# A change to a kernel

A Trainium2 kernel in raw Bass. Each change is traced through the code before it is run; then its result is given, and at the end why.

## The inputs

From the reference program:

~~~python
D_MODEL = 1024
BATCH = 1
SEQ = 512
DEPTH = 2
CTX_LEN = 256
GRID_W = 64
N_EVEN = (DEPTH + 1) // 2
N_ODD = DEPTH // 2
N_MOD = 9
D_FF = 2816
FFN_RES = 0.5
EPS = 1e-6
Q_BLOCK = 128
ROPE_THETA = 10000.0
CONV_CH = 512
CONV_K = 31
MLA_HEADS = 8
MLA_NOPE = 64
MLA_ROPE = 32
MLA_V = 64
Q_LORA = 384
KV_LORA = 256
MLA_SCALE = (MLA_NOPE + MLA_ROPE) ** -0.5
GQA_HEADS = 8
GQA_KV_HEADS = 2
GQA_GROUP = GQA_HEADS // GQA_KV_HEADS
GQA_HD = 64
GQA_SCALE = GQA_HD ** -0.5
FNET_GROUPS = 4
FNET_CH = 128
EVEN_IN = 2 * CONV_CH + Q_LORA + KV_LORA + MLA_ROPE
EVEN_MIX = CONV_CH + MLA_HEADS * MLA_V
ODD_Q = GQA_HEADS * GQA_HD
ODD_KV = GQA_KV_HEADS * GQA_HD
ODD_F = FNET_GROUPS * FNET_CH
ODD_IN = ODD_Q + 2 * ODD_KV + ODD_F
ODD_MIX = ODD_Q + ODD_F
kernel_name = 'hybrid_conv_mla_gqa_fnet_diffusion_trunk'
_drawn_inputs = setup_inputs
def setup_inputs(seed: int = 0) -> dict:
    key = jax.random.key(seed)
    keys = jax.random.split(key, 32)
    ks = iter([keys[i] for i in range(32)])
    D = D_MODEL
    def nrm(shape, scale):
        return jax.random.normal(next(ks), shape, jnp.float32) * scale
    def gain(shape):
        return 1.0 + nrm(shape, 0.02)
    return {
        'x': nrm((BATCH, SEQ, D), 1.0),
        'c': nrm((BATCH, D), 1.0),
        'ctx': nrm((BATCH, CTX_LEN, D), 1.0),
        'c_ctx': nrm((D,), 1.0),
        'w_mod': nrm((DEPTH, D, N_MOD * D), 0.5 * D ** -0.5),
        'b_mod': nrm((DEPTH, N_MOD * D), 0.02),
        'g_pre': gain((DEPTH, 3, D)),
        'g_post': gain((DEPTH, 3, D)),
        'ffn_w_gate': nrm((DEPTH, 2, D, D_FF), D ** -0.5),
        'ffn_w_up': nrm((DEPTH, 2, D, D_FF), D ** -0.5),
        'ffn_w_down': nrm((DEPTH, 2, D_FF, D), D_FF ** -0.5),
        'ev_w_in': nrm((N_EVEN, D, EVEN_IN), D ** -0.5),
        'ev_conv_w': nrm((N_EVEN, CONV_K, CONV_CH), CONV_K ** -0.5),
        'ev_conv_b': nrm((N_EVEN, CONV_CH), 0.02),
        'ev_ln_g': gain((N_EVEN, CONV_CH)),
        'ev_ln_b': nrm((N_EVEN, CONV_CH), 0.02),
        'ev_g_cq': gain((N_EVEN, Q_LORA)),
        'ev_w_uq': nrm((N_EVEN, Q_LORA, MLA_HEADS * (MLA_NOPE + MLA_ROPE)), Q_LORA ** -0.5),
        'ev_g_ckv': gain((N_EVEN, KV_LORA)),
        'ev_w_ukv': nrm((N_EVEN, KV_LORA, MLA_HEADS * (MLA_NOPE + MLA_V)), KV_LORA ** -0.5),
        'ev_w_out': nrm((N_EVEN, EVEN_MIX, D), EVEN_MIX ** -0.5),
        'od_w_in': nrm((N_ODD, D, ODD_IN), D ** -0.5),
        'od_g_qn': gain((N_ODD, GQA_HD)),
        'od_g_kn': gain((N_ODD, GQA_HD)),
        'od_w_out': nrm((N_ODD, ODD_MIX, D), ODD_MIX ** -0.5),
    }
def setup_inputs(seed=0):
    import zlib
    import numpy as np
    out = dict(_drawn_inputs(seed))
    spreads = {}
    factors = {'g_pre': 4.832,
     'g_post': 5.656,
     'ev_conv_b': 5.846,
     'ev_ln_g': 8.0,
     'ev_ln_b': 8.0,
     'ev_g_cq': 8.0,
     'ev_g_ckv': 8.0,
     'od_g_qn': 8.0,
     'od_g_kn': 8.0}
    for name, (base, spread) in spreads.items():
        noise = np.random.default_rng([zlib.crc32(name.encode()), seed]).standard_normal(out[name].shape)
        drawn = base * np.exp(spread * noise) if base else spread * noise
        out[name] = __import__('jax').numpy.asarray(drawn.astype(out[name].dtype))
    for name, factor in factors.items():
        out[name] = (out[name] * factor).astype(out[name].dtype)
    return out
~~~

## The kernel

This version passes the check below. Parts that the changes do not touch are left out, as marked.

~~~python
from contextlib import ExitStack
import numpy as np
import concourse.bass as bass
from concourse import mybir
F32 = mybir.dt.float32
F32R = mybir.dt.float32r
ACT = mybir.ActivationFunctionType
ALU = mybir.AluOpType
AX_X = mybir.AxisListType.X
P = 128
D = 1024
KD = D // P
CTX, SEQ = 256, 512
TOK = CTX + SEQ
# ... lines 15 to 23 left out
ALL, XONLY = (SEG_C, SEG_X), (SEG_X,)
CONV_CH, CONV_K = 512, 31
KC = CONV_CH // P
HALO = CONV_K // 2
GAPPED = CTX + HALO + SEQ
PADDED = GAPPED + 2 * HALO
HEADS, NOPE, ROPE, VD = 8, 64, 32, 64
# ... lines 31 to 34 left out
GQA_HEADS, GQA_KV, HD = 8, 2, 64
# ... lines 36 to 45 left out
V_GPRE, V_GPOST, V_C, V_CCTX, V_CONVB, V_LNG, V_LNB, V_GCQ = 0, 48, 96, 104, 112, 116, 120, 124
# ... lines 47 to 69 left out
    for at, v in ((C_N1024, -0.5 / D), (C_N384, -0.5 / Q_LORA), (C_N256, -0.5 / KV_LORA),
                  (C_M512, 1.0 / CONV_CH), (C_N512, -0.5 / CONV_CH)):
# ... lines 72 to 91 left out
def trunk(nc, x_in, c_in, ctx_in, c_ctx_in, w_mod, b_mod, g_pre, g_post, w_gate, w_up, w_down,
# ... lines 93 to 100 left out
    def sem(name):
        if name not in names:
            names[name] = ctx.enter_context(nc.semaphore(name))
        return names[name]
    with ctx:
# ... lines 106 to 108 left out
        sq = sb(ctx, "sq", [P, 2, TOK])
# ... lines 110 to 177 left out
        ps = ctx.enter_context(nc.psum_tensor("ps", [P, 8 * 512], F32))
        def tile(bank, c0=0, n=TOK, r0=0, r1=P):
            return ps[r0:r1, bank * 512 + 256 + c0:bank * 512 + 256 + c0 + n]
# ... lines 181 to 183 left out
        w_hi, w_lo, w_done = sem("w_hi"), sem("w_lo"), sem("w_done")
# ... lines 185 to 191 left out
        def known(i):
            return isinstance(i, int)
# ... lines 194 to 206 left out
        y_zero, y_done, y_sq, y_acc, y_sum, y_t = (sem(n) for n in ("y_zero", "y_done", "y_sq", "y_acc", "y_sum", "y_t"))
        n_ln, n_r0, n_r2, n_b, n_rstd = (sem(n) for n in ("n_ln", "n_r0", "n_r2", "n_b", "n_rstd"))
        silu_done, hid_f, hid_hi, hid_lo, down_done = (sem(n) for n in ("silu_done", "hid_f", "hid_hi", "hid_lo", "down_done"))
# ... lines 210 to 218 left out
        def _(sp):
# ... lines 220 to 309 left out
                sp.wait_ge(sem("o_lo"), 4)
# ... lines 311 to 341 left out
        def _(pool):
            def load_mod(i, c, layer, unit, k):
# ... lines 344 to 349 left out
                pool.dma_start(mod_raw[:, c % MOD_SLOTS, :], blocks[bass.ds(b0, P, 9), :]).then_inc(
# ... lines 351 to 381 left out
            pool.wait_ge(w_done, 64)
# ... lines 383 to 391 left out
            with pool.Fori(0, 4) as i:
                for a in range(12):
# ... lines 394 to 396 left out
                    nc.gpsimd.tensor_scalar(prob[:, a % 2, 0:n], prob[:, a % 2, 0:n],
                                            small[:, 6 + a % 2:7 + a % 2], None, ALU.mult).then_inc(sem("e_pn"), 1)
# ... lines 399 to 404 left out
            with pool.Fori(0, 4) as i:
                for a in range(8):
                    pool.wait_ge(sem("o_ri"), i * 8 + (a + 1))
                    held(a)
                    nc.gpsimd.tensor_scalar(o_prob[:, a % 2, :], o_prob[:, a % 2, :],
                                            small[:, 6 + a % 2:7 + a % 2], None, ALU.mult).then_inc(sem("o_pn"), 1)
            zero_y(3, 48)
        @block.tensor
        def _(pe):
            def weight(half, c, k, width, at=0, m=P):
                return w_half[half][:, c % SLOTS, k * width + at:k * width + at + m]
            def modulate(i, c):
                pe.wait_ge(m_lo, i * 24 + (c + 1))
                k = c % 8
                if k == 0 and (not known(i) or c > 0):
# ... lines 420 to 426 left out
            def project(i, per, c, place, segs, width=P, h_ready=None, mods=(), korder=range(KD), waits=None):
                pe.wait_ge(w_lo, i * per + (c + 1))
                for at, k in enumerate(korder):
                    if h_ready is not None:
                        pe.wait_ge(h_lo, h_ready + k + 1)
                    if waits is not None:
                        waits(k)
                    for p_, (a, b_) in enumerate(PASSES):
                        for c0, n, _ in segs:
                            mm = pe.matmul(tile(place, c0, n, 0, width), weight(a, c, k, width, 0, width),
                                           h[:, k, b_, c0:c0 + n], start=(at == 0 and p_ == 0),
                                           stop=(at == KD - 1 and p_ == 2))
                    if at == 3 and mods:
                        modulate(i, mods[0])
                mm.then_inc(w_done, 1)
                if mods:
                    modulate(i, mods[1])
            def ffn(q, segs):
                b, fi = BASE[q], ffn_at[q]
                nt = KD * len(segs)
                tiles = down_tiles(segs)
                y0, d0 = y_base[q], 165 * fi
                def up(i, c, t, first, m0):
                    for j in range(4):
# ... lines 451 to 454 left out
                        project(i, 12, c + j, 2 * (j % 2), segs, h_ready=8 * q if first and j == 0 else None,
                                mods=(m0 + 2 * j, m0 + 2 * j + 1) if m0 is not None else ())
                def down(i, c, t, m0):
# ... lines 458 to 465 stand in the diff
                                               hid[:, t % 2, kk, b_, c0:c0 + n],
                                               start=(kk == 0 and p_ == 0), stop=(kk == 1 and p_ == 2))
                            if idx == nt - 1:
                                mm.then_inc(w_done, 1)
                        if idx < nt - 1:
                            mm.then_inc(down_done, 1)
                        if m0 is not None and idx % 4 == 3:
                            modulate(i, m0 + idx // 4)
                up(0, b, 0, True, 16 if q == 0 else None)
                with pe.Fori(0, 5) as i:
# ... lines 476 to 480 left out
            def add_squares(n, done, segs):
                pe.wait_ge(y_acc, done)
                for c0, w, _ in segs:
                    mm = pe.matmul(tile(0, c0, w), n1024, sum_sq[:, c0:c0 + w], start=True, stop=True)
                mm.then_inc(y_sum, 1)
            def square_x(q, segs):
                for k in range(KD):
                    pe.wait_ge(x_sq, 8 * q + k + 1)
                    for c0, w, _ in segs:
                        mm = pe.matmul(tile(2, c0, w), n1024, sq[:, k % 2, c0:c0 + w],
# ... lines 491 to 497 left out
                                          m_sum[0:r, l, j, :], idm[0:r, 0:r])
                mm.then_inc(rows_t, 1)
            def even_pair(i, e):
# ... lines 501 to 508 stand in the diff
                            for c0, n, _ in ALL:
                                mm = pe.matmul(tile(2 * hh, c0, n, 0, QK), weight(a, b + 2 * e, k, 2 * QK, hh * QK, QK),
                                               cn[:, k, b_, c0:c0 + n], start=(k == 0 and p_ == 0),
                                               stop=(k == KQ - 1 and p_ == 2))
                    mm.then_inc(sem("e_q") if hh == 0 else w_done, 1)
                for k in range(KKV):
                    for p_, (a, b_) in enumerate(PASSES):
                        for c0, n, _ in ALL:
                            mm = pe.matmul(tile(4, c0, n), weight(a, b + 2 * e + 1, k, P), cn[:, KQ + k, b_, c0:c0 + n],
                                           start=(k == 0 and p_ == 0), stop=(k == KKV - 1 and p_ == 2))
                mm.then_inc(w_done, 1)
# ... lines 520 to 523 left out
                def score(a):
# ... lines 525 to 528 left out
                    else:
                        pe.wait_ge(sem("e_exp"), pair(12, a - 1))
                    q0 = CTX + j * P if j < 4 else (j - 4) * P
                    for p_, (qa, kb) in enumerate(PASSES):
                        for c0, n, _ in (ALL if j < 4 else (SEG_C,)):
# ... lines 534 to 536 left out
                def turn(a):
                    pe.wait_ge(sem("e_pn"), pair(12, a + 1))
                    if a >= 1:
                        pe.wait_ge(sem("e_pt_lo"), pair(12, a))
                    else:
                        pe.wait_ge(sem("e_k_lo"), pair(2, 2))
                    for kt in range(6 if a % 6 < 4 else 2):
                        mm = pe.transpose(tile(4, kt * P, P), prob[:, a % 2, kt * P:(kt + 1) * P], idm)
                    mm.then_inc(sem("e_tr"), 1)
                def values(hh, context):
# ... lines 547 to 553 stand in the diff
                            mm = pe.matmul(bank_(7 if context else 6, n), e_vz[:, kt, a, hh * VD:hh * VD + P],
                                           pt[:, kt, b_, 0:n], start=(hh == 0 and kt == 0 and p_ == 0),
                                           stop=(hh == 1 and kt == keys - 1 and p_ == 2))
                    mm.then_inc(sem("e_pv"), 1)
                score(0)
                score(1)
                for a in range(12):
# ... lines 561 to 563 left out
                    if a % 6 == 3:
                        values(a // 6, False)
                    if a % 6 == 5:
# ... lines 567 to 579 stand in the diff
                    elif m == 1:
                        pe.wait_ge(sem("e_u"), 4)
                    else:
                        pe.wait_ge(sem("e_cf"), m - 1)
                    project(0, 4, b + 8 + m, 2 * (m % 2), ALL, width=P if m < 5 else ROPE)
                pe.wait_ge(sem("e_consts"), 32)
                for m in range(5):
                    pe.wait_ge(sem("e_csq"), m + 1)
                    at = (C_N384 if m < KQ else C_N256) - C_N384
                    for c0, n, _ in ALL:
                        mm = pe.matmul(tile(4 if m < KQ else 6, c0, n),
                                       e_mats[:, at:at + P], sq[:, m % 2, c0:c0 + n],
# ... lines 592 to 599 left out
                for j in range(6):
                    if j >= 2:
                        pe.wait_ge(sem("e_v"), j - 1)
                    for k in range(KKV):
# ... lines 604 to 609 left out
                        if j == 5:
                            mm.then_inc(w_done, 1)
# ... lines 612 to 615 left out
                with pe.Fori(0, 2) as i:
                    for e in range(2):
                        even_pair(i, e)
                for n_ in range(2):
                    for c in range(KC):
# ... lines 621 to 624 left out
                        for c0, n, _ in ALL:
                            at = (C_M512, C_N512)[n_] - C_N384
                            g0 = c0 + HALO if c0 else 0
                            src = u[:, c, g0:g0 + n] if n_ == 0 else sq[:, c % 2, c0:c0 + n]
# ... lines 629 to 631 left out
                def attn_then_conv(k):
                    if k >= 4:
                        pe.wait_ge(sem("e_o_lo"), 4)
                    else:
                        pe.wait_ge(sem("e_ln_lo"), k + 1)
                for c in range(KD):
                    if c < 2:
                        pe.wait_ge(n_rstd, N_LN + 1)
                    else:
                        pe.wait_ge(y_done, y_base[1] + c - 1)
                    project(0, 4, b + E_OUT + c, 2 * (c % 2), ALL, korder=(4, 5, 6, 7, 0, 1, 2, 3),
                            waits=attn_then_conv if c == 0 else None)
            def odd_mixer():
# ... lines 645 to 658 left out
                for g in range(4):
# ... lines 660 to 674 left out
                    for j in range(4):
# ... lines 676 to 680 left out
                        if g == 3:
                            mm.then_inc(w_done, 1)
# ... lines 683 to 690 left out
                with pe.Fori(0, 2) as i:
                    for e in range(2):
                        odd_pair(i, e)
                for c in range(KD):
                    if c < 2:
                        pe.wait_ge(sem("o_lo"), 4)
                    else:
                        pe.wait_ge(y_done, y_base[4] + c - 1)
                    project(0, 4, b + O_OUT + c, 2 * (c % 2), XONLY)
            def head_sum(m):
# ... lines 701 to 703 left out
                for c0, w, _ in (XONLY if m < 4 else ALL):
                    mm = pe.matmul(tile(6, c0, w), o_mats[:, 0, :], sq[:, m % 2, c0:c0 + w], start=True, stop=True)
# ... lines 706 to 712 left out
            def odd_pair(i, e):
                pair = lambda per, c: i * (2 * per) + (e * per + c)
                def score(a):
# ... lines 716 to 724 stand in the diff
                            keys = k_dup[:, bass.ds(i, 1), kb, c0:c0 + n].rearrange("p a c -> p (a c)")
                            mm = pe.matmul(tile(2 * (a % 2), c0, n), qz[:, hh, qa, j * P:(j + 1) * P], keys,
                                           start=(p_ == 0), stop=(p_ == 2))
# ... lines 728 to 734 stand in the diff
                def values(hh):
# ... lines 736 to 742 stand in the diff
                                           start=(hh == 0 and kt == 0 and p_ == 0),
                                           stop=(hh == 1 and kt == 5 and p_ == 2))
                    mm.then_inc(sem("o_pv"), 1)
# ... lines 746 to 802 left out
        def _(act):
            copy = lambda dst, src: nc.scalar.activation(dst, src, ACT.Copy)
            def split(i, per, c):
                act.wait_ge(w_loaded[c % RAWS], i * (8 * per) + 16 * (c // RAWS + 1))
                if not known(i) or i * per + c >= SLOTS:
                    act.wait_ge(w_done, i * per + (c - SLOTS + 1))
                copy(w_half[0][:, c % SLOTS, :], raw[:, c % RAWS, :]).then_inc(w_hi, 1)
# ... lines 810 to 828 left out
            def square_x(q, segs):
                c0, n = places(segs)
                for k in range(KD):
# ... lines 832 to 834 left out
                    nc.scalar.activation(sq[:, k % 2, c0:c0 + n], x[:, k, c0:c0 + n], ACT.Square).then_inc(x_sq, 1)
            def pre(q, segs):
                c0, n = places(segs)
                norm(N_PRE[q], tile(2, c0, n), t[:, 0, c0:c0 + n], t[:, 1, c0:c0 + n], x_sum, 8 * q + KD)
                for k in range(KD):
                    act.wait_ge(h_t, 8 * q + k + 1)
                    for c0_, n_, j in segs:
                        ins = nc.scalar.activation(h[:, k, 0, c0_:c0_ + n_], t[:, k % 2, c0_:c0_ + n_], ACT.Identity,
                                                   bias=mod[:, q, 0, k, j:j + 1])
                    ins.then_inc(h_hi, 1)
            def square_y(q, k, segs, n_tiles):
                c0, n = places(segs)
                act.wait_ge(y_done, y_end[q] - n_tiles * (KD - 1 - k))
                if k >= 2:
                    act.wait_ge(y_acc, 8 * q + k - 1)
                nc.scalar.activation(sq[:, k % 2, c0:c0 + n], y[:, k, c0:c0 + n], ACT.Square).then_inc(y_sq, 1)
# ... lines 851 to 853 left out
            def ffn(q, segs):
                b, fi = BASE[q], ffn_at[q]
                c0, n = places(segs)
                def up(i, c, t_, m0):
                    for j in range(4):
# ... lines 859 to 865 left out
                        if j % 2 == 0:
                            act.wait_ge(w_done, i * 12 + (c + j + 1))
                            act.wait_ge(hid_f, i * 4 + f)
                            nc.scalar.activation(sq[:, 0, c0:c0 + n], tile(0, c0, n), ACT.Silu).then_inc(silu_done, 1)
                        else:
                            act.wait_ge(hid_f, i * 4 + (f + 1))
                            copy(hid[:, t_ % 2, j // 2, 0, c0:c0 + n], sq[:, 1, c0:c0 + n]).then_inc(hid_hi, 1)
                def down(i, c, m0):
# ... lines 874 to 879 left out
                    split(i, 12, c + 4)
                up(0, b, 0, 16 if q == 0 else None)
                with act.Fori(0, 5) as i:
# ... lines 883 to 886 left out
                if q != 5:
                    split(0, 12, b + 64 + 3)
                for k in range(KD):
                    square_y(q, k, segs, len(segs))
                if q != 5:
                    split(0, 12, b + 64 + 4)
            def even_pair(i, e):
                b = BASE[1] + E_PAIR
                pair = lambda per, c: i * (2 * per) + (e * per + c)
                split(i, 4, b + 2 * e + 3)
                for hh in range(2):
                    if hh == 0:
                        act.wait_ge(sem("e_q"), pair(1, 1))
                    else:
                        act.wait_ge(w_done, i * 4 + (b + 2 * e + 1))
                    copy(q_f[0:QK, hh, :], tile(2 * hh, 0, TOK, 0, QK)).then_inc(sem("e_qf"), 1)
                act.wait_ge(w_done, i * 4 + (b + 2 * e + 2))
                for hh in range(2):
                    copy(k_h[0:NOPE, hh, 0, :], tile(4, 0, TOK, hh * NOPE, (hh + 1) * NOPE)).then_inc(sem("e_k_hi"), 1)
                split(i, 4, b + 2 * e + 4)
# ... lines 907 to 909 left out
                for hh in range(2):
                    at = act.snap(i * 4 * VD + (2 * e + hh) * VD)
                    copy(e_vz[:, :, 0, 2 * VD * hh:2 * VD * hh + VD], v_all[:, :, bass.ds(at, VD)]).then_inc(sem("e_vz_hi"), 1)
                for s_ in range(14):
# ... lines 914 to 924 left out
                    if s_ < 12:
# ... lines 926 to 930 left out
                        nc.scalar.activation(prob[:, a % 2, 0:n], tile(2 * (a % 2), 0, n), ACT.Exp,
                                             bias=small[:, 2 + a % 2:3 + a % 2], scale=MLA_SCALE,
                                             accum_out=small[:, 4 + a % 2:5 + a % 2]).then_inc(sem("e_exp"), 1)
                at = act.snap(i * 2 + (4 + e))
                act.wait_ge(sem("e_pv"), pair(4, 4))
                for place, c0, n in ((bank_(6), CTX, SEQ), (bank_(7, CTX), 0, CTX)):
                    copy(h[:, bass.ds(at, 1), 0, c0:c0 + n].rearrange("p a c -> p (a c)"), place).then_inc(sem("e_o_hi"), 1)
# ... lines 938 to 950 stand in the diff
                    if m < 5:
                        copy(cqkv[:, m, :], tile(2 * (m % 2))).then_inc(sem("e_cf"), 1)
                    else:
                        copy(q_f[NOPE:QK, 0, :], tile(2, 0, TOK, 0, ROPE)).then_inc(sem("e_cf"), 1)
                for m in range(5):
# ... lines 956 to 958 left out
                    else:
                        act.wait_ge(sem("e_u"), 4)
                    nc.scalar.activation(sq[:, m % 2, :], cqkv[:, m, :], ACT.Square).then_inc(sem("e_csq"), 1)
# ... lines 962 to 972 left out
                split(0, 4, b + E_V + 3)
                for j in range(6):
                    if j < 5:
                        act.wait_ge(sem("e_vmm"), j + 1)
                    else:
                        act.wait_ge(w_done, b + E_V + 2)
                    copy(v_all[:, j, :], bank_(2 + j % 2)).then_inc(sem("e_v"), 1)
                split(0, 4, b + E_V + 4)
# ... lines 981 to 983 left out
                with act.Fori(0, 2) as i:
                    for e in range(2):
                        even_pair(i, e)
                for c in range(KC):
# ... lines 988 to 990 left out
                    for c0, n, _ in ALL:
                        g0 = c0 + HALO if c0 else 0
                        ins = nc.scalar.activation(sq[:, c % 2, c0:c0 + n], u[:, c, g0:g0 + n], ACT.Square)
                    ins.then_inc(sem("e_dsq"), 1)
                norm(N_LN, tile(2), prob[:, 0, :], prob[:, 1, :], sem("e_lsum"), 2 * KC)
                for c in range(KC):
                    act.wait_ge(sem("e_lt"), c + 1)
                    nc.scalar.activation(sq[:, c % 2, :], sq[:, c % 2, :], ACT.Silu, scale=vecs[:, V_LNG + c:V_LNG + c + 1],
                                         bias=vecs[:, V_LNB + c:V_LNB + c + 1]).then_inc(sem("e_act"), 1)
                    act.wait_ge(sem("e_act"), c + 1)
                    copy(h[:, c, 0, :], sq[:, c % 2, :]).then_inc(sem("e_ln_hi"), 1)
                for c in range(KD):
                    split(0, 4, b + E_OUT + c + 3)
# ... lines 1004 to 1006 left out
            def odd_mixer():
                b = BASE[4]
                act.wait_ge(x_aside, 32)
                for m in range(10):
                    split(0, 4, b + m + 3)
                    act.wait_ge(w_done, b + m + 1)
                    place = 2 * (m % 2)
                    if m < 4:
                        ins = copy(q4[:, m, :], tile(place, CTX, SEQ))
                    elif m < 6:
                        ins = copy(kv_f[:, m - 4, :], tile(place))
                    else:
                        ins = copy(f4[:, m - 6, :], tile(place, CTX, SEQ))
                    ins.then_inc(sem("o_pf"), 1)
# ... lines 1021 to 1028 left out
                split(0, 4, b + O_DFT + 3)
                for g in range(4):
# ... lines 1031 to 1041 left out
                    else:
                        act.wait_ge(w_done, b + O_DFT + 4)
                    copy(h[:, 4 + g, 0, CTX:TOK], bank_(4)).then_inc(sem("o_fn_hi"), 1)
                for c in range(1, 4):
                    split(0, 4, b + O_DFT + c + 3)
# ... lines 1047 to 1049 left out
                for g in range(GQA_KV):
                    r = slice(g * HD, (g + 1) * HD)
                    copy(k_dup[r, g, 0, :], kv_f[r, 0, :]).then_inc(sem("o_k_hi"), 1)
                act.wait_ge(sem("o_vtf"), 1)
# ... lines 1054 to 1060 stand in the diff
                        odd_pair(i, e)
                for c in range(KD):
                    split(0, 4, b + O_OUT + c + 3)
                    square_y(4, c, XONLY, 1)
            def head_square(m):
# ... lines 1066 to 1070 left out
                nc.scalar.activation(sq[:, m % 2, TOK - n:TOK], src, ACT.Square).then_inc(sem("o_qsq"), 1)
# ... lines 1072 to 1074 left out
                    act.wait_ge(n_rstd, N_Q + m)
                norm(N_Q + m, tile(6, TOK - n, n), o_prob[:, 0, TOK - n:TOK], o_prob[:, 1, TOK - n:TOK],
                     sem("o_qsum"), m + 1)
# ... lines 1078 to 1084 stand in the diff
                for s_ in range(10):
# ... lines 1086 to 1093 stand in the diff
                        a = s_
                        act.wait_ge(sem("o_nm"), pair(8, a + 1))
                        if a >= 2:
                            act.wait_ge(sem("o_tr"), pair(8, a - 1))
                        nc.scalar.activation(o_prob[:, a % 2, :], tile(2 * (a % 2)), ACT.Exp,
                                             bias=small[:, 2 + a % 2:3 + a % 2], scale=GQA_SCALE,
                                             accum_out=small[:, 4 + a % 2:5 + a % 2]).then_inc(sem("o_exp"), 1)
                act.wait_ge(sem("o_pv"), pair(2, 2))
                copy(h[:, bass.ds(at, 1), 0, CTX:TOK].rearrange("p a c -> p (a c)"), bank_(6)).then_inc(sem("o_hi"), 1)
            for c in range(3):
                split(0, 4, c)
# ... lines 1105 to 1109 left out
            for k in range(KD):
# ... lines 1111 to 1113 left out
                nc.scalar.activation(sq[:, k % 2, :], x[:, k, :], ACT.Square).then_inc(x_sq, 1)
# ... lines 1115 to 1142 left out
        def _(dve):
            tt, stt, copy = nc.vector.tensor_tensor, nc.vector.scalar_tensor_tensor, nc.vector.tensor_copy
            def f(ap):
                return ap.bitcast(F32)
            def split(i, per, c):
                dve.wait_ge(w_hi, i * per + (c + 1))
                tt(w_half[1][:, c % SLOTS, :], raw[:, c % RAWS, :], f(w_half[0][:, c % SLOTS, :]),
                   ALU.subtract).then_inc(w_lo, 1)
            def split_mod(i, c):
                dve.wait_ge(m_hi, i * 24 + (c + 1))
                tt(m_half[1][:, c % MOD_SLOTS, :], mod_raw[:, c % MOD_SLOTS, :], f(m_half[0][:, c % MOD_SLOTS, :]),
                   ALU.subtract).then_inc(m_lo, 1)
            def norm(n, src, ra, rb, out_):
                dve.wait_ge(n_r2, n + 1)
                stt(ra, src, -0.5 * EPS, ra, ALU.add, ALU.mult).then_inc(n_b, 1)
                dve.wait_ge(n_b, n + 1)
                stt(out_, ra, 1.5, rb, ALU.add, ALU.mult).then_inc(n_rstd, 1)
# ... lines 1160 to 1162 left out
            def pre(q, segs):
                c0, n = places(segs)
                norm(N_PRE[q], tile(2, c0, n), t[:, 0, c0:c0 + n], t[:, 1, c0:c0 + n], rstd[:, c0:c0 + n])
                for k in range(KD + 1):
                    if k < KD:
                        if k >= 2:
                            dve.wait_ge(h_lo, 8 * q + k - 1)
                        for c0, n, j in segs:
                            ins = stt(t[:, k % 2, c0:c0 + n], x[:, k, c0:c0 + n], coef_pre[:, q, k, j:j + 1],
                                      rstd[:, c0:c0 + n], ALU.mult, ALU.mult)
                        ins.then_inc(h_t, 1)
                    if k >= 1:
                        dve.wait_ge(h_hi, 8 * q + k)
                        for c0, n, j in segs:
                            ins = stt(h[:, k - 1, 1, c0:c0 + n], t[:, (k - 1) % 2, c0:c0 + n], mod[:, q, 0, k - 1, j:j + 1],
                                      f(h[:, k - 1, 0, c0:c0 + n]), ALU.add, ALU.subtract)
                        ins.then_inc(h_lo, 1)
            def add_square(q, k, segs):
                c0, n = places(segs)
                dve.wait_ge(y_sq, 8 * q + k + 1)
                if k == 0:
                    copy(sum_sq[:, c0:c0 + n], sq[:, 0, c0:c0 + n]).then_inc(y_acc, 1)
                else:
                    dve.wait_ge(y_acc, 8 * q + k)
                    tt(sum_sq[:, c0:c0 + n], sum_sq[:, c0:c0 + n], sq[:, k % 2, c0:c0 + n], ALU.add).then_inc(y_acc, 1)
            def post(q, segs):
                c0, n = places(segs)
                norm(N_POST[q], tile(0, c0, n), t[:, 0, c0:c0 + n], t[:, 1, c0:c0 + n], rstd[:, c0:c0 + n])
                for k in range(KD + 1):
                    if k < KD:
                        if k >= 2:
                            dve.wait_ge(x_new, 8 * (q + 1) + k - 1)
                        for c0, n, j in segs:
                            ins = stt(t[:, k % 2, c0:c0 + n], y[:, k, c0:c0 + n], coef_post[:, q, k, j:j + 1],
                                      rstd[:, c0:c0 + n], ALU.mult, ALU.mult)
                        ins.then_inc(y_t, 1)
# ... lines 1199 to 1203 left out
            def columns(layers, r, done):
                dve.wait_ge(rows_in, 32 if done == 1 else 96)
                for l in range(layers):
                    tt(m_sum[0:r, l, :, :], m_rows[0:r, l, 0:4:2, :], m_rows[0:r, l, 1:4:2, :], ALU.add).then_inc(rows_sum, 1)
                dve.wait_ge(rows_sum, 1 if done == 1 else 3)
                for l in range(layers):
                    for j in range(2):
                        ins = tt(m_sum[0:r, l, j, :], m_sum[0:r, l, j, :], m_bias[0:r, l, :], ALU.add)
                ins.then_inc(rows_full, 1)
                dve.wait_ge(rows_t, done)
                flat = mod[:, :, :, :, :].rearrange("p q a k j -> p (q a k) j")
                for l in range(layers):
                    for j in range(2):
                        ins = copy(flat[:, 72 * l:72 * l + r, j], bank_(0)[:, (l * 2 + j) * 72:(l * 2 + j) * 72 + r])
# ... lines 1218 to 1221 left out
                for j in range(2):
                    ins = stt(coef_pre[:, 0:nq, :, j], mod[:, 0:nq, 1, :, j], 1.0, gain(V_GPRE, 0, nq), ALU.add, ALU.mult)
                    if done == 2:
                        for q in range(6):
                            ins = stt(coef_post[:, q, :, j], mod[:, q, 2, :, j], 1.0 if q % 3 == 1 else 0.5,
# ... lines 1227 to 1229 left out
            def ffn(q, segs):
                b, fi = BASE[q], ffn_at[q]
                c0, n = places(segs)
                nt = KD * len(segs)
                tiles = down_tiles(segs)
                def up(i, c, t_, m0):
                    for j in range(4):
# ... lines 1237 to 1240 left out
                        if j % 2 == 1:
# ... lines 1242 to 1245 left out
                            tt(sq[:, 1, c0:c0 + n], sq[:, 0, c0:c0 + n], tile(2, c0, n), ALU.mult).then_inc(hid_f, 1)
# ... lines 1247 to 1249 left out
                def add_tile(i, c, t_, idx):
                    d, (s0, w, _), place = tiles[idx]
                    if idx < nt - 1:
                        dve.wait_ge(down_done, i * 2 * (nt - 1) + (165 * fi + t_ * (nt - 1) + idx + 1))
                    else:
                        dve.wait_ge(w_done, i * 12 + (c + 2))
                    tt(y[:, d, s0:s0 + w], y[:, d, s0:s0 + w], place, ALU.add).then_inc(y_done, 1)
# ... lines 1257 to 1283 left out
            def conv_tap(chunk, count, k):
                src = u[:, bass.ds(chunk, 1), k % CONV_K:k % CONV_K + GAPPED].rearrange("p a c -> p (a c)")
                if k == 0:
# ... lines 1287 to 1290 left out
                    copy(taps[:, 0:CONV_K], cw[:, bass.ds(chunk, 1), :].rearrange("p a k -> p (a k)")).then_inc(sem("e_tap"), 1)
                    copy(taps[:, CONV_K:CONV_K + 1], cb[:, bass.ds(chunk, 1)]).then_inc(sem("e_tap"), 1)
                    dve.wait_ge(sem("e_tap"), chunk * 2 + 2)
                    nc.vector.tensor_scalar(sum_sq[:, :], src, taps[:, 0:1], None, ALU.mult).then_inc(sem("e_conv"), 1)
                elif k < CONV_K:
                    dve.wait_ge(sem("e_conv"), count + k)
                    stt(sum_sq[:, :], src, taps[:, k:k + 1], sum_sq[:, :], ALU.mult, ALU.add).then_inc(sem("e_conv"), 1)
# ... lines 1298 to 1304 left out
            def rope(rows, q_ap, rot, tab, tmp, step, count, done):
                tt(tmp, rot, tab[rows, 1, :], ALU.mult).then_inc(step, 1)
                tt(q_ap, q_ap, tab[rows, 0, :], ALU.mult).then_inc(step, 1)
                dve.wait_ge(step, count + 2)
                tt(q_ap, q_ap, tmp, ALU.add).then_inc(done, 1)
            def even_pair(i, e):
# ... lines 1311 to 1313 left out
                split(i, 4, b + 2 * e + 3)
                r = slice(NOPE, QK)
                for hh in range(2):
                    dve.wait_ge(sem("e_k_hi"), pair(2, hh + 1))
                    tt(k_h[0:NOPE, hh, 1, :], tile(4, 0, TOK, hh * NOPE, (hh + 1) * NOPE), f(k_h[0:NOPE, hh, 0, :]),
                       ALU.subtract).then_inc(sem("e_k_lo"), 1)
                split(i, 4, b + 2 * e + 4)
                for hh in range(2):
                    dve.wait_ge(sem("e_rot"), pair(2, hh + 1))
                    rope(r, q_f[r, hh, CTX:TOK], tile(2 * hh, CTX, SEQ, NOPE, QK), e_rope, sq[r, hh, CTX:TOK],
                         sem("e_qrs"), pair(4, 2 * hh), sem("e_qr"))
                for hh in range(2):
                    dve.wait_ge(sem("e_q_hi"), pair(2, hh + 1))
                    tt(q_h[0:QK, hh, 1, :], q_f[0:QK, hh, :], f(q_h[0:QK, hh, 0, :]), ALU.subtract).then_inc(sem("e_q_lo"), 1)
                at = [dve.snap(i * 4 * VD + (2 * e + hh) * VD) for hh in range(2)]
                for hh in range(2):
                    dve.wait_ge(sem("e_vz_hi"), pair(2, hh + 1))
                    d0 = 2 * VD * hh
                    ins = tt(e_vz[:, :, 1, d0:d0 + VD], v_all[:, :, bass.ds(at[hh], VD)], f(e_vz[:, :, 0, d0:d0 + VD]), ALU.subtract)
                ins.then_inc(sem("e_vz_lo"), 1)
                taps_ = iter(range(16 * e, 16 * e + 16))
                for s_ in range(14):
                    if s_ < 12:
# ... lines 1337 to 1341 left out
                        nc.vector.tensor_scalar(small[:, 2 + a % 2:3 + a % 2], small[:, a % 2:a % 2 + 1], -MLA_SCALE, None,
                                                ALU.mult).then_inc(sem("e_nm"), 1)
                    if 1 <= s_ <= 12:
                        a = s_ - 1
                        dve.wait_ge(sem("e_exp"), pair(12, a + 1))
# ... lines 1347 to 1349 left out
                    if s_ >= 2:
# ... lines 1351 to 1354 left out
                        tt(pt[:, 0:kt, 1, q0:q0 + P], tile(4, 0, kt * P).rearrange("p (k q) -> p k q", q=P),
                           f(pt[:, 0:kt, 0, q0:q0 + P]), ALU.subtract).then_inc(sem("e_pt_lo"), 1)
                dst = dve.snap(i * 2 + (4 + e))
                dve.wait_ge(sem("e_o_hi"), pair(2, 2))
                for place, c0, n in ((bank_(6), CTX, SEQ), (bank_(7, CTX), 0, CTX)):
                    hi, lo = (h[:, bass.ds(dst, 1), g, c0:c0 + n].rearrange("p a c -> p (a c)") for g in range(2))
                    ins = tt(lo, place, f(hi), ALU.subtract)
                ins.then_inc(sem("e_o_lo"), 1)
            def even_mixer():
# ... lines 1364 to 1381 stand in the diff
                    for g in range(11 * m, min(11 * m + 11, 64)):
                        conv(g // 32, g // 32 * 32, g % 32, g % 32 + 1)
                dve.wait_ge(sem("e_consts"), 32)
# ... lines 1385 to 1387 left out
                for g, (place, first, last) in enumerate(((4, 0, KQ), (6, KQ, 5))):
                    norm(N_CQ + g, tile(place), prob[:, 0, :], prob[:, 1, :], rstd_e[:, :])
                    for m in range(first, last):
                        gain = vecs[:, V_GCQ + m:V_GCQ + m + 1] if m < KQ else vecs[:, V_GCKV + m - KQ:V_GCKV + m - KQ + 1]
                        stt(cqkv[:, m, :], cqkv[:, m, :], gain, rstd_e[:, :], ALU.mult, ALU.mult).then_inc(sem("e_ct"), 1)
                    for m in range(first, last):
                        dve.wait_ge(sem("e_cn_hi"), m + 1)
                        tt(cn[:, m, 1, :], cqkv[:, m, :], f(cn[:, m, 0, :]), ALU.subtract).then_inc(sem("e_cn_lo"), 1)
                for hh in range(2):
                    dve.wait_ge(sem("e_kpe_hi"), hh + 1)
                    tt(k_h[r, hh, 1, :], q_f[r, 0, :], f(k_h[r, hh, 0, :]), ALU.subtract).then_inc(sem("e_kpe_lo"), 1)
                split(0, 4, b + E_V + 3)
                split(0, 4, b + E_V + 4)
                with dve.Fori(0, 2) as i:
                    for e in range(2):
                        even_pair(i, e)
                for c in range(KC):
                    if c == 0:
                        dve.wait_ge(sem("e_lsum"), KC)
                    for c0, n, _ in ALL:
                        g0 = c0 + HALO if c0 else 0
                        ins = tt(u[:, c, g0:g0 + n], u[:, c, g0:g0 + n], tile(0, c0, n), ALU.subtract)
                    ins.then_inc(sem("e_d"), 1)
                norm(N_LN, tile(2), prob[:, 0, :], prob[:, 1, :], rstd_e[:, :])
                for c in range(KC + 1):
                    if c < KC:
                        if c >= 2:
                            dve.wait_ge(sem("e_ln_lo"), c - 1)
                        for c0, n, _ in ALL:
                            g0 = c0 + HALO if c0 else 0
                            ins = tt(sq[:, c % 2, c0:c0 + n], u[:, c, g0:g0 + n], rstd_e[:, c0:c0 + n], ALU.mult)
                        ins.then_inc(sem("e_lt"), 1)
                    if c >= 1:
                        dve.wait_ge(sem("e_ln_hi"), c)
                        tt(h[:, c - 1, 1, :], sq[:, (c - 1) % 2, :], f(h[:, c - 1, 0, :]), ALU.subtract).then_inc(sem("e_ln_lo"), 1)
                out_tiles(1, b + E_OUT, ALL)
                dve.wait_ge(x_back, 16)
            def out_tiles(q, b, segs):
                c0, n = places(segs)
                for c in range(KD):
                    split(0, 4, b + c + 3)
                    dve.wait_ge(w_done, b + c + 1)
                    copy(y[:, c, c0:c0 + n], tile(2 * (c % 2), c0, n)).then_inc(y_done, 1)
# ... lines 1431 to 1433 left out
            def odd_mixer():
                b = BASE[4]
                dve.wait_ge(x_aside, 32)
                for m in range(10):
                    split(0, 4, b + m + 3)
                    if m == 4:
                        dve.wait_ge(sem("o_dft_hi"), 1)
                        tt(dft_c[:, 1, :], o_mats[:, 2:4, :].rearrange("p a c -> p (a c)"), f(dft_c[:, 0, :]), ALU.subtract).then_inc(sem("o_dftc"), 1)
# ... lines 1442 to 1446 left out
                for g in range(4):
                    dve.wait_ge(sem("o_f_hi"), g + 1)
                    tt(f_h[:, 1, :], f4[:, g, :], f(f_h[:, 0, :]), ALU.subtract).then_inc(sem("o_f_lo"), 1)
                    for j in range(4):
                        dve.wait_ge(sem("o_ab_hi"), 4 * g + j + 1)
                        tt(ab[:, j, 1, :], bank_(2 * (j % 2), 2 * P), f(ab[:, j, 0, :]), ALU.subtract).then_inc(sem("o_ab_lo"), 1)
# ... lines 1453 to 1455 left out
                    tt(h[:, 4 + g, 1, CTX:TOK], bank_(4), f(h[:, 4 + g, 0, CTX:TOK]), ALU.subtract).then_inc(sem("o_fn_lo"), 1)
                for c in range(1, 4):
                    split(0, 4, b + O_DFT + c + 3)
                for g in range(GQA_KV):
                    r = slice(g * HD, (g + 1) * HD)
                    dve.wait_ge(sem("o_k_hi"), g + 1)
                    tt(k_dup[r, g, 1, :], kv_f[r, 0, :], f(k_dup[r, g, 0, :]), ALU.subtract).then_inc(sem("o_k_lo"), 1)
# ... lines 1463 to 1467 left out
                with dve.Fori(0, 2) as i:
                    at = dve.snap(i * HD)
                    for hh in range(2):
                        dve.wait_ge(sem("o_vz_hi"), i * 2 + (hh + 1))
                        d0 = 2 * VD * hh
                        ins = tt(o_vz[:, :, 1, d0:d0 + VD], v_t[:, :, bass.ds(at, HD)], f(o_vz[:, :, 0, d0:d0 + VD]), ALU.subtract)
                    ins.then_inc(sem("o_vz_lo"), 1)
# ... lines 1475 to 1478 left out
            def head_gain(m):
# ... lines 1480 to 1483 left out
                stt(x_, x_, vecs[:, g:g + 1], rstd_o[:, TOK - n:TOK], ALU.mult, ALU.mult).then_inc(sem("o_qn"), 1)
# ... lines 1485 to 1488 left out
            def odd_pair(i, e):
# ... lines 1490 to 1496 left out
                for s_ in range(10):
                    if s_ < 8:
                        a = s_
                        dve.wait_ge(sem("o_s"), pair(8, a + 1))
# ... lines 1501 to 1506 left out
                        dve.wait_ge(sem("o_exp"), pair(8, a + 1))
# ... lines 1508 to 1513 left out
                           f(o_pt[:, :, 0, q0:q0 + P]), ALU.subtract).then_inc(sem("o_pt_lo"), 1)
                dve.wait_ge(sem("o_hi"), pair(1, 1))
                hi, lo = (h[:, bass.ds(at, 1), g, CTX:TOK].rearrange("p a c -> p (a c)") for g in range(2))
                tt(lo, bank_(6), f(hi), ALU.subtract).then_inc(sem("o_lo"), 1)
# ... lines 1518 to 1571 left out
~~~

## The check

Each version is built for the chip and then run in the instruction-level simulator with its race detector on. The run must end, and the outputs must be finite and agree with the reference within bounds. A version can fail by a data race, a semaphore race, a deadlock, NaN or inf, wrong values, a read of memory that it has not written, or a refusal by the build. The simulator fills memory that was never written with NaN and refuses most reads of bytes that still belong to an earlier tile.

## Change 1, to the kernel above

~~~diff
--- before.py
+++ after.py
@@ -458,8 +458,8 @@
                     pe.wait_ge(w_lo, i * 12 + (c + 2))
                     pe.wait_ge(hid_lo, i * 4 + (22 * fi + 2 * t + 2))
                     for idx, (d, (c0, n, _), place) in enumerate(tiles):
-                        if not known(i) or idx >= 2 or t > 0:
-                            pe.wait_ge(y_done, i * 2 * nt + (y0 + t * nt + max(idx - 1, 0)))
+                        if idx >= 2:
+                            pe.wait_ge(y_done, i * 2 * nt + (y0 + t * nt + idx - 1))
                         for kk in range(2):
                             for p_, (a, b_) in enumerate(PASSES):
                                 mm = pe.matmul(place, w_half[a][:, (c + kk) % SLOTS, d * P:(d + 1) * P],
@@ -501,8 +501,6 @@
                 b = BASE[1] + E_PAIR
                 pair = lambda per, c: i * (2 * per) + (e * per + c)
                 pe.wait_ge(w_lo, i * 4 + (b + 2 * e + 2))
-                pe.wait_ge(sem("e_exp"), pair(12, 0))
-                pe.wait_ge(sem("e_pt_lo"), pair(12, 0))
                 for hh in range(2):
                     for k in range(KQ):
                         for p_, (a, b_) in enumerate(PASSES):
@@ -547,7 +545,6 @@
                     pe.wait_ge(sem("e_pt_lo"), pair(12, 6 * hh + (6 if context else 4)))
                     if hh == 0 and not context:
                         pe.wait_ge(sem("e_vz_lo"), pair(1, 1))
-                        pe.wait_ge(sem("e_o_lo"), pair(1, 0))
                     keys, n = (2, CTX) if context else (6, SEQ)
                     for kt in range(keys):
                         for p_, (a, b_) in enumerate(PASSES):
@@ -567,13 +564,10 @@
                         values(a // 6, True)
             def even_mixer():
                 b = BASE[1]
-                with pe.Fori(0, 2) as i:
-                    for c in range(4):
-                        if c % 2 == 0:
-                            pe.wait_ge(sem("e_sig"), i * 2 + c // 2)
-                        else:
-                            pe.wait_ge(sem("e_u"), i * 2 + c // 2)
-                        project(i, 4, b + c, 2 * (c % 2), ALL, h_ready=8 if c == 0 else None)
+                for c in range(8):
+                    if c >= 2:
+                        pe.wait_ge(sem("e_u" if c % 2 else "e_sig"), c // 2)
+                    project(0, 4, b + c, 2 * (c % 2), ALL, h_ready=8 if c == 0 else None)
                 for m in range(6):
                     if m == 0:
                         pe.wait_ge(sem("e_sig"), 4)
@@ -716,9 +710,7 @@
                     hh, j = a // 4, a % 4
                     if a < 2:
                         pe.wait_ge(sem("o_qz_lo"), pair(2, 2))
-                        if a == 0:
-                            pe.wait_ge(sem("o_exp"), pair(8, 0))
-                    if a >= 1:
+                    else:
                         pe.wait_ge(sem("o_exp"), pair(8, a - 1))
                     for p_, (qa, kb) in enumerate(PASSES):
                         for c0, n, _ in ALL:
@@ -728,7 +720,8 @@
                     mm.then_inc(sem("o_s"), 1)
                 def turn(a):
                     pe.wait_ge(sem("o_pn"), pair(8, a + 1))
-                    pe.wait_ge(sem("o_pt_lo"), pair(8, a))
+                    if a >= 1:
+                        pe.wait_ge(sem("o_pt_lo"), pair(8, a))
                     for kt in range(6):
                         mm = pe.transpose(tile(4, kt * P, P), o_prob[:, a % 2, kt * P:(kt + 1) * P], idm)
                     mm.then_inc(sem("o_tr"), 1)
@@ -736,7 +729,6 @@
                     pe.wait_ge(sem("o_pt_lo"), pair(8, 4 * hh + 4))
                     if hh == 0:
                         pe.wait_ge(sem("o_vz_lo"), i + 1)
-                        pe.wait_ge(sem("o_lo"), pair(1, 0))
                     for kt in range(6):
                         for p_, (a, b_) in enumerate(PASSES):
                             mm = pe.matmul(bank_(6), o_vz[:, kt, a, hh * VD:hh * VD + P], o_pt[:, kt, b_, :],
@@ -938,13 +930,13 @@
             def even_mixer():
                 b = BASE[1]
                 act.wait_ge(x_aside, 16)
-                with act.Fori(0, 2) as i:
-                    for c in range(4):
-                        split(i, 4, b + c + 3)
-                        if c % 2 == 0:
-                            act.wait_ge(w_done, i * 4 + (b + c + 1))
-                            act.wait_ge(sem("e_u"), i * 2 + c // 2)
-                            nc.scalar.activation(sq[:, 0, :], tile(0), ACT.Sigmoid).then_inc(sem("e_sig"), 1)
+                for c in range(8):
+                    split(0, 4, b + c + 3)
+                    if c % 2 == 0:
+                        act.wait_ge(w_done, b + c + 1)
+                        if c:
+                            act.wait_ge(sem("e_u"), c // 2)
+                        nc.scalar.activation(sq[:, 0, :], tile(0), ACT.Sigmoid).then_inc(sem("e_sig"), 1)
                 for m in range(6):
                     split(0, 4, b + 8 + m + 3)
                     act.wait_ge(w_done, b + 8 + m + 1)
@@ -1054,7 +1046,6 @@
                 act.wait_ge(sem("o_zero"), 2)
                 with act.Fori(0, 2) as i:
                     at = act.snap(i * HD)
-                    act.wait_ge(sem("o_pv"), i * 4)
                     for hh in range(2):
                         copy(o_vz[:, :, 0, 2 * VD * hh:2 * VD * hh + VD], v_t[:, :, bass.ds(at, HD)]).then_inc(sem("o_vz_hi"), 1)
                     for e in range(2):
@@ -1078,7 +1069,6 @@
             def odd_pair(i, e):
                 pair = lambda per, c: i * (2 * per) + (e * per + c)
                 at = act.snap(i * 2 + e)
-                act.wait_ge(sem("o_s"), pair(8, 0))
                 for hh in range(2):
                     r = slice(hh * HD, (hh + 1) * HD)
                     copy(qz[r, hh, 0, :], q4[r, bass.ds(at, 1), :].rearrange("p a c -> p (a c)")).then_inc(sem("o_qz_hi"), 1)
@@ -1086,8 +1076,8 @@
                     if s_ >= 2:
                         a = s_ - 2
                         act.wait_ge(sem("o_tr"), pair(8, a + 1))
-                        if a % 4 == 0:
-                            act.wait_ge(sem("o_pv"), pair(2, a // 4))
+                        if a == 4:
+                            act.wait_ge(sem("o_pv"), pair(2, 1))
                         copy(o_pt[:, :, 0, a % 4 * P:(a % 4 + 1) * P],
                              tile(4).rearrange("p (k q) -> p k q", q=P)).then_inc(sem("o_pt_hi"), 1)
                     if s_ < 8:
@@ -1364,18 +1354,15 @@
                 b = BASE[1]
                 dve.wait_ge(x_aside, 16)
                 dve.wait_ge(sem("e_zero"), 3)
-                with dve.Fori(0, 2) as i:
-                    for c in range(4):
-                        split(i, 4, b + c + 3)
-                        if c % 2 == 1:
-                            dve.wait_ge(w_done, i * 4 + (b + c + 1))
-                            dve.wait_ge(sem("e_sig"), i * 2 + (c // 2 + 1))
-                            at = i * 2 + c // 2
-                            for c0, n, _ in ALL:
-                                g0 = c0 + HALO + (HALO if c0 else 0)
-                                ins = tt(u[:, bass.ds(at, 1), g0:g0 + n].rearrange("p a c -> p (a c)"),
-                                         tile(2, c0, n), sq[:, 0, c0:c0 + n], ALU.mult)
-                            ins.then_inc(sem("e_u"), 1)
+                for c in range(8):
+                    split(0, 4, b + c + 3)
+                    if c % 2 == 1:
+                        dve.wait_ge(w_done, b + c + 1)
+                        dve.wait_ge(sem("e_sig"), c // 2 + 1)
+                        for c0, n, _ in ALL:
+                            g0 = c0 + HALO + (HALO if c0 else 0)
+                            ins = tt(u[:, c // 2, g0:g0 + n], tile(2, c0, n), sq[:, 0, c0:c0 + n], ALU.mult)
+                        ins.then_inc(sem("e_u"), 1)
                 dve.wait_ge(sem("e_u"), 4)
                 for m in range(6):
                     split(0, 4, b + 8 + m + 3)
~~~

### Trace

1. The hunks in diff order.
 - PE `ffn.down`: the `y_done` wait before tiles idx 0 and 1 goes; idx >= 2 keeps the same count. It touches the two `place` PSUM areas.
 - PE `even_pair` start: two waits go (`e_exp`, `e_pt_lo`), guarding tile(0), tile(2), tile(4).
 - PE even `values`: the `e_o_lo` wait goes (banks 6 and 7).
 - PE `even_mixer`: a `Fori` of 2 by 4 becomes 8 unrolled projections (tile(0), tile(2), `e_sig`, `e_u`).
 - PE odd `score`: `o_exp` is waited only for a >= 2 (tile(0), tile(2)).
 - PE odd `turn`: `o_pt_lo` is waited only for a >= 1 (tile(4)).
 - PE odd `values`: the `o_lo` wait goes (bank 6).
 - ACT `even_mixer`: unrolled (`sq[:, 0]`).
 - ACT `odd_mixer`: the `o_pv` wait before `o_vz` goes.
 - ACT `odd_pair`: the `o_s` wait before `qz` goes, and `o_pv` is kept only at a == 4 (`o_pt`).
 - DVE `even_mixer`: unrolled (`u[:, c // 2, ...]`).

2. `down`, counts. Tile idx waits for `y_done` at base + t*nt + idx-1, so idx 2 needs add 0 and idx 3 needs add 1. That is the count for two areas used in turn. By the same rule, idx 0 of a `down` needs add nt-2 of the previous `down`, and idx 1 needs add nt-1. The old code required base + t*nt for both; the new code requires nothing from `y_done`. The question is whether another wait orders those adds.

3. The order of `up` and `down`. `up(0, b, 0, ...)` takes chunks 0 to 3. Five trips of 12 chunks reach 63, and ACT's `split(0, 12, b + 64 + 3)` shows the last `down` at chunk 64. A trip holds two `up` (4 chunks each) and two `down` (2 each). `hid[:, t % 2, ...]` has two buffers, which fits `up(t+1)` issued ahead of `down(t)`; the lines with the calls (476 to 480) are left out. With that order a trip ends in `down` of t=9 at chunks 62 and 63, followed directly by `down` of t=10 at 64 and 65.

4. A middle pair, `down(0)` then `up(2)` then `down(1)`. The `up` between them needs its own tile(0) and tile(2) released, and its weights split by DVE. If DVE follows the same order, its `up(2)` work comes after the adds of `down(0)`. The Trainium skill's VectorE queue is strict FIFO, so a wait on that later work covers the adds. The exact wait is in lines 451 to 454, left out. The middle pairs look covered.

5. The last pair, t=9 then t=10, has no `up` between. The remaining waits of `down(10)` are
 `pe.wait_ge(w_lo, i * 12 + (c + 2))`
 `pe.wait_ge(hid_lo, i * 4 + (22 * fi + 2 * t + 2))`
 The second is 22*fi + 22, met by the hidden tiles of `up(10)`, which DVE makes before `down(9)`. It orders no add of `down(9)`.

6. Does `w_lo` order them? The first wait asks for the split of chunk 65. Splits run three chunks ahead (`split(0, 4, b + c + 3)` stands before the consumer work in `out_tiles` and in both mixers), so chunk 65 is the c+3 split of `down(9)`, c = 62. Its slot needs only chunk 61 finished: `act.wait_ge(w_done, i * per + c - SLOTS + 1)`. SLOTS is 4, which fits the loops of four chunks with fixed slots. So it can run before the tiles of `down(9)`. The c+4 split, `split(i, 12, c + 4)` at the end of ACT's `down`, is chunk 66, which `down(10)` does not wait for. DVE's own `down` is in lines 1257 to 1283, left out; only a c+3 split placed behind all the adds would close this.

7. With nt = 16 the end of `down(9)` goes so. PE before idx 15 waits for 14 adds, which is adds 0 to 13. It issues idx 15 and moves to `down(10)`, idx 0, in the area of idx 14. Add 14 (`tt(y[...], y[...], place, ALU.add)`) was released by `down_done` and may still be reading. Then idx 1 writes the area of idx 15, whose add waits for `w_done` at c+2, raised by idx 15's last matmul. Nothing printed makes PE wait for that add. TensorE writes a bank that VectorE is reading: the Trainium skill's PSUM page calls that a collision which the hardware does not arbitrate. With nt = 8 the same holds for adds 6 and 7.

8. `even_pair` start. In the previous pair PE ran `turn(11)`, waiting for `e_pn` at `pair(12, 12)`. Pool's scaling uses the reciprocal of the exp sum, so all twelve exps had read their tiles. `values(1, True)` waits for `e_pt_lo` at `pair(12, 6 * 1 + 6)`, 12, so tile(4) is free too. For i=0, e=0 the removed counts were 0. Closed.

9. Even `values`. DVE reads banks 6 and 7 in `tt(lo, place, ...)`, after `e_o_hi`. The next pair's `values` waits for `e_pt_lo` at `pair(12, 4)`, raised by later DVE instructions, and DVE's FIFO order puts the earlier reads before it. ACT's copies precede through `e_o_hi`. Closed.

10. Unrolled projections. Old i=1, c=2 gave `e_sig` at 3; new c=6 gives 6//2 = 3. Old i=1, c=3 gave `e_u` 3; new c=7 gives 3. Weights: `w_lo` at b+c+1 equals i*4 + b + c' + 1. Raw slots: with RAWS = 2 the loop's i*32 equals four more chunks, 16*2. ACT at c=2 waits for `e_u` 1 before overwriting `sq[:, 0]`; at c=0 the old count was 0. DVE at c=7 waits for `e_sig` 4 and writes `u[:, 3, ...]`, the same bytes as `bass.ds(at, 1)` with at=3. The integer index gives a [P, n] operand like `u[:, c, g0:g0 + n]` elsewhere. Closed by equal counts.

11. Odd `score` and `turn`. For a=1 the old count was `pair(8, 0)`, the previous pair's exps. PE's earlier `turn(7)` waited for `o_pn` at `pair(8, 8)`, behind all those exps. For a=2, `pair(8, 1)` still frees tile(0). `turn(0)` needs the previous eight `o_pt_lo`, which `values(1)` awaited through 4*1+4 = 8. Closed.

12. Odd `values`. `o_pt_lo` at `pair(8, 4)` follows the previous `o_lo` in DVE order, so bank 6 was read. Closed.

13. ACT in the odd block. Each `odd_pair` ends with `act.wait_ge(sem("o_pv"), pair(2, 2))`: after i=0, e=1 that is 4, the very count of the removed `i * 4`. It frees `o_vz` and `o_pt`, and matmuls complete in order on PE, so the scores that read `qz` are finished too. At a == 4, `pair(2, 1)` is unchanged. Closed.

14. Weighing. Every removal in the attention pairs is covered by another wait, and the unrolling keeps all counts. The boundary between the last two `down` calls of an FFN is not covered by any printed line: PE's writes at idx 0 and 1 and DVE's last two adds are unordered. The forecast is a data race in PSUM, first in the FFN of q=0. The doubt left is the omitted call order and DVE's split position.

Verdict before the run: it fails with a data race (chance of passing: 30 in 100).

### Result

The version failed with a data race.

~~~text
PsumBankConflict: PSUM bank conflict (core 0): PE WRITE(ps) and the earlier DVE READ(ps) both use PSUM bank 4, partitions 0-31, and nothing orders them: the earlier instruction is DVE instruction #464 and engine PE is only synchronized with DVE instructions through #463.
Prior Instruction I-11148 : DVE TensorTensor wait:S[down_done]>=R[DVE_tmp_11145] out=[dt.float32@y_set+5376:[[6144, 128], [1, 256]]] in=[dt.float32@y_set+5376:[[6144, 128], [1, 256]], dt.float32@ps_set+2304:[[4096, 128], [1, 256]]] op=AluOpType.add  update:S[y_done]++1
Current Instruction I-2618 :  PE Matmult wait:S[hid_lo]>=22 out=[dt.float32@ps_set+2304:[[4096, 128], [1, 256]]] in=[dt.float32r@hid_set:[[6144, 128], [1, 256]], dt.float32r@w_hi_set:[[4096, 128], [1, 128]]] start_tensor_calc=True stop_tensor_calc=False tile_size=(128, 128) tile_position=(0, 0) 
~~~

## Trying a fix

Step 7 found it. `hid_lo` >= 22 marks `down` of t=10; PE writes bank 4 at its idx 0. DVE #464 is add idx 14 of t=9 (`y` offset 5376, row 7), while PE knows DVE only through #463. That call needs its `y_done` waits back.

~~~diff
--- before.py
+++ after.py
@@ -459,6 +459,6 @@
                     pe.wait_ge(hid_lo, i * 4 + (22 * fi + 2 * t + 2))
                     for idx, (d, (c0, n, _), place) in enumerate(tiles):
-                        if idx >= 2:
-                            pe.wait_ge(y_done, i * 2 * nt + (y0 + t * nt + idx - 1))
+                        if idx >= 2 or known(i):
+                            pe.wait_ge(y_done, i * 2 * nt + (y0 + t * nt + max(idx - 1, 0)))
                         for kk in range(2):
                             for p_, (a, b_) in enumerate(PASSES):
~~~

In the closing `down`, outside the `Fori`, idx 0 and idx 1 again wait for `y0 + 10 * nt`, which all adds through t=9 reach without PE, so no deadlock arises. The count is the one that passed before. Calls inside the loop stay without the wait; the intervening `up` likely orders them, and the run passed those of q=0 before this report. What remains is a fault hidden in the later attention changes, which the trace found covered. Chance of passing: 87 in 100.

The patched version passed the check.

The pass confirms that the wait in the last `down` cures the race. The patched version was not run on a chip. Idx 0 now waits for add 15 of t=9 too, one add more than step 2 asks. "reach without PE" is too strong: add 15 waits for `w_done`, which PE has already raised by then. The pass shows that the calls inside the `Fori` are ordered without the wait; that the `up` between them does it is inferred, since its waits are in left-out lines. No run tested the other hunks alone.

## Why change 1 failed

The deciding rule is on the Trainium skill's PSUM page: a TensorE write and a VectorE read in one bank and quadrant at the same time collide, nothing arbitrates, and the read may return wrong data. A run on a chip could thus go wrong too (none was made). Before the change, `t > 0` kept the wait at idx 0 and 1 of the last call, for `y0 + t * nt`.

The trace in hindsight. The forecast was right, by the real cause. Steps 5 and 7 decided it, and both hold. Steps 3, 4 and 6 rested on left-out lines: the order of `up` and `down`, and where DVE splits. The result settles that no split closes the gap. The patched version keeps the other removals, so the simulator accepted them. The clash at idx 1 with add 15 is likely the same fault; no message names it, and the restored count covers it.

To carry over. When a wait that frees a PSUM area is dropped at the start of a repeated block, check each pair of consecutive calls, above all a peeled last call with no other work in between, for a wait that still covers the final reads of the previous call.
